# A change to a kernel

A Trainium2 kernel in raw Bass. Each change is traced through the code before it is run; then its result is given, and at the end why.

## The inputs

From the reference program:

~~~python
D_MODEL = 2048
BATCH = 1
SEQ = 512
DEPTH = 1
D_MIX = D_MODEL
D_ATTN = D_MIX // 2
D_CONV = D_MIX - D_ATTN
ATTN_HEAD_DIM = 64
ATTN_VALUE_DIM = 2 * ATTN_HEAD_DIM
N_ATTN_HEADS = D_ATTN // ATTN_VALUE_DIM
QK_COLS = N_ATTN_HEADS * 2 * ATTN_HEAD_DIM
V_COLS = N_ATTN_HEADS * ATTN_VALUE_DIM
GLU_COLS = 2 * D_CONV
D_IN_PROJ = 2 * QK_COLS + V_COLS + GLU_COLS
CONV_WIDTH = 31
QUERY_BLOCK = 128
REL_BUCKETS = 32
REL_MAX_EXACT = REL_BUCKETS // 2
REL_MAX_DISTANCE = 128
PEER_HEADS = 8
PEER_N_KEYS = 128
PEER_N_EXPERTS = PEER_N_KEYS * PEER_N_KEYS
PEER_KEY_DIM = 256
PEER_HALF_DIM = PEER_KEY_DIM // 2
PEER_TOPK = 16
PEER_TOKEN_BLOCK = 128
LN_EPS = 1e-5
DEEPNORM_ALPHA = (2.0 * DEPTH) ** 0.25
DEEPNORM_BETA = (8.0 * DEPTH) ** -0.25
kernel_name = "hybrid_diffattn_conformer_peer_deepnorm"
_drawn_inputs = setup_inputs
def setup_inputs(seed: int = 0) -> dict:
    key = jax.random.key(seed)
    ks = jax.random.split(key, 24)
    f32 = jnp.float32
    nrm = lambda k, shape: jax.random.normal(k, shape, f32)
    L = DEPTH
    return {
        "x": nrm(ks[0], (BATCH, SEQ, D_MODEL)),
        "w_in": nrm(ks[1], (L, D_MODEL, D_IN_PROJ)) * D_MODEL ** -0.5,
        "b_glu": 0.02 * nrm(ks[2], (L, GLU_COLS)),
        "conv_w": nrm(ks[3], (L, CONV_WIDTH, D_CONV)) * CONV_WIDTH ** -0.5,
        "conv_b": 0.02 * nrm(ks[4], (L, D_CONV)),
        "conv_ln_g": 1.0 + 0.02 * nrm(ks[5], (L, D_CONV)),
        "conv_ln_b": 0.02 * nrm(ks[6], (L, D_CONV)),
        "lambda_q1": 0.1 * nrm(ks[7], (L, ATTN_HEAD_DIM)),
        "lambda_k1": 0.1 * nrm(ks[8], (L, ATTN_HEAD_DIM)),
        "lambda_q2": 0.1 * nrm(ks[9], (L, ATTN_HEAD_DIM)),
        "lambda_k2": 0.1 * nrm(ks[10], (L, ATTN_HEAD_DIM)),
        "subln_g": 1.0 + 0.02 * nrm(ks[11], (L, ATTN_VALUE_DIM)),
        "rel_bias": 0.1 * nrm(ks[12], (REL_BUCKETS, N_ATTN_HEADS)),
        "w_out": nrm(ks[13], (L, D_MIX, D_MODEL)) * (D_MIX ** -0.5) * DEEPNORM_BETA,
        "ln1_g": 1.0 + 0.02 * nrm(ks[14], (L, D_MODEL)),
        "ln1_b": 0.02 * nrm(ks[15], (L, D_MODEL)),
        "peer_wq": nrm(ks[16], (L, D_MODEL, PEER_HEADS * PEER_KEY_DIM)) * D_MODEL ** -0.5,
        "peer_keys": nrm(ks[17], (L, PEER_HEADS, 2, PEER_N_KEYS, PEER_HALF_DIM)) * PEER_HALF_DIM ** -0.5,
        "peer_u": nrm(ks[18], (L, PEER_N_EXPERTS, D_MODEL)) * D_MODEL ** -0.5,
        "peer_v": nrm(ks[19], (L, PEER_N_EXPERTS, D_MODEL)) * DEEPNORM_BETA,
        "ln2_g": 1.0 + 0.02 * nrm(ks[20], (L, D_MODEL)),
        "ln2_b": 0.02 * nrm(ks[21], (L, D_MODEL)),
    }
def setup_inputs(seed=0):
    import zlib
    import numpy as np
    out = dict(_drawn_inputs(seed))
    spreads = {}
    factors = {'b_glu': 2.91,
     'conv_ln_g': 2.832,
     'conv_ln_b': 3.117,
     'lambda_q2': 3.453,
     'lambda_k2': 5.172,
     'ln2_g': 8.247,
     'ln2_b': 7.945,
     'lambda_q1': 3.561,
     'lambda_k1': 4.627,
     'subln_g': 2.932}
    for name, (base, spread) in spreads.items():
        noise = np.random.default_rng([zlib.crc32(name.encode()), seed]).standard_normal(out[name].shape)
        drawn = base * np.exp(spread * noise) if base else spread * noise
        out[name] = __import__('jax').numpy.asarray(drawn.astype(out[name].dtype))
    for name, factor in factors.items():
        out[name] = (out[name] * factor).astype(out[name].dtype)
    return out
~~~

## The kernel

This version passes the check below. Parts that the changes do not touch are left out, as marked.

~~~python
import math
from contextlib import ExitStack, contextmanager
import numpy as np
import concourse.bass as bass
from concourse import mybir
from concourse.alu_op_type import AluOpType as ALU
F32 = mybir.dt.float32
F32R = mybir.dt.float32r
BF16 = mybir.dt.bfloat16
U32 = mybir.dt.uint32
ACT = mybir.ActivationFunctionType
AX_X = mybir.AxisListType.X
P = 128
T = 512
TT = T // P
D = 2048
KT = D // P
CB = 512
HEADS = 8
DH = 64
DC = 1024
CT = DC // P
TAPS = 31
BUCKETS = 32
MAX_EXACT = BUCKETS // 2
MAX_DISTANCE = 128
PH = 8
NK = 128
TOPK = 16
HC = 2 * PH
EPS = 1e-5
ALPHA = 2.0 ** 0.25
LAMBDA_INIT = 0.8 - 0.6 * math.exp(-0.3 * 0)
MASKED = -1.0e30
TAKEN = -3.0e38
QK_COLS = HEADS * 2 * DH
V_COL0 = 2 * QK_COLS
GLU_COL0 = V_COL0 + HEADS * 2 * DH
PIECES = 4
LOADS = KT // PIECES
B_QK, B_V, B_OUT, B_WQ, BLOCKS = 4, 8, 10, 14, 18
GROUPS = NK // PIECES
ROUTE_CHUNKS = 6
GATE_CHUNKS = 4
QUADS = P // 4 // GATE_CHUNKS
STORE_CHUNKS = 4
AHEAD = TT * (ROUTE_CHUNKS + GATE_CHUNKS) + STORE_CHUNKS
AHEAD_GROUPS = AHEAD // PIECES
BV = 640
SPAN = T + P - 1
def bucket_ranges():
    out = [[] for _ in range(BUCKETS)]
    for n in range(T):
        b = n
        if n >= MAX_EXACT:
            b = MAX_EXACT + int(math.log(n / MAX_EXACT) / math.log(MAX_DISTANCE / MAX_EXACT) * (BUCKETS - MAX_EXACT))
            b = min(b, BUCKETS - 1)
        out[b].append(n)
    return [(o[0], o[-1]) if o else None for o in out]
class Steps:
    def __init__(self, eng, sem, start=0):
        self.eng, self.sem, self.total = eng, sem, start
    def __call__(self, ins):
        self.total = self.total + 1
        return ins.then_inc(self.sem, 1)
    def wait(self, behind=0):
        self.eng.wait_ge(self.sem, self.total - behind)
    @contextmanager
    def loop(self, start, end, per):
        before = self.total
        with self.eng.Fori(start, end) as i:
            self.total = before + (i - start) * per
            yield i
        self.total = before + (end - start) * per
def layer(nc, x, w_in, b_glu, conv_w, conv_b, conv_ln_g, conv_ln_b, lq1, lk1, lq2, lk2, subln_g,
          rel_bias, w_out, ln1_g, ln1_b, peer_wq, peer_keys, peer_u, peer_v, ln2_g, ln2_b, out):
    bias_rows = nc.dram_tensor("bias_rows", [HEADS, BV], F32, kind="Internal")
    gates = nc.dram_tensor("gates", [NK, NK, T], F32, kind="Internal")
    acts = nc.dram_tensor("acts", [NK, NK, T], F32, kind="Internal")
    scores_d = nc.dram_tensor("scores", [TT, P, HC * NK], F32, kind="Internal")
    resid = nc.dram_tensor("resid", [TT, P, D], F32, kind="Internal")
    top = [16512]
    def place(name, shape, dt, at=None):
        size = int(np.prod(shape[1:])) * {F32: 4, F32R: 4, BF16: 2, U32: 4}[dt]
        if at is None:
            at = top[0]
            top[0] += (size + 31) // 32 * 32
        return nc.alloc_sbuf_tensor_at(name, shape, dt, offset=at), at, at + size
    def fixed(name, shape, dt):
        return place(name, shape, dt)[0]
    actT = fixed("actT", [P, 2, KT, T], F32R)
    raw, RAW, _ = place("raw", [P, 2, PIECES, CB], F32)
    hl, HL, _ = place("hl", [P, PIECES, 2, CB], F32R)
    acc, ACC, _ = place("acc", [P, TT, D], F32)
    ident = fixed("ident", [P, P], F32)
    ones = fixed("ones", [P, P], F32)
# ... lines 97 to 112 left out
    X = top[0]
    END = 229344
    def region(name, shape, dt, at):
        h, _, end = place(name, shape, dt, at)
        assert end <= END, (name, end - END)
        return h, (end + 31) // 32 * 32
    xrow, _ = region("xrow", [P, TT, D], F32, ACC)
# ... lines 120 to 155 left out
    gbuf, e_ = region("gbuf", [P, NK, P], F32, X)
# ... lines 157 to 160 left out
    raw_v, e_ = region("raw_v", [P, 2, PIECES, CB], F32, X)
    gb2, _ = region("gb2", [P, 2, D], F32, X)
    hl_v, e_ = region("hl_v", [P, PIECES, 2, CB], F32R, e_)
# ... lines 164 to 168 left out
    with ctx:
        psum = ctx.enter_context(nc.psum_tensor("psum", [P, 8, CB], F32))
        def sem(name):
            return ctx.enter_context(nc.semaphore(name))
# ... lines 173 to 245 left out
        g_mm = sem("g_mm")
        g_ev = sem("g_ev")
        g_out = [sem(f"g_out{r}") for r in range(4)]
# ... lines 249 to 253 left out
        res_in = sem("res_in")
# ... lines 255 to 259 left out
        ut_lo = sem("ut_lo")
# ... lines 261 to 269 left out
        RT_STEPS = 136
        PARAMS = 11 * 16
        PRODUCTS = ((0, 0), (0, 1), (1, 0))
        def wait_bank(eng, b, c):
            if c < 3:
                eng.wait_ge(bank_done, b * 3 + (c + 1))
            else:
                eng.wait_ge(piece_used, b * KT + (KT + PIECES))
        block = ctx.enter_context(nc.Block())
        @block.sync
        def _(sp):
            for tt in range(TT):
                sp.dma_start(xrow[:, tt, :], x[0, tt * P:(tt + 1) * P, :]).then_inc(x_in[tt], 16)
            def load(n, slot, w, row, col, dst=raw):
                if not (isinstance(n, int) and n < 2):
                    sp.wait_ge(piece_lo, n * PIECES - PIECES)
                src = w[0, bass.ds(row, PIECES * P), bass.ds(col, CB)]
                sp.dma_start(dst[:, slot, :, :], src.rearrange("(j p) c -> p j c", p=P)).then_inc(raw_in[slot], 16)
            def load_block(b, w, col, r0=0):
                for r in range(r0, LOADS):
                    load(b * LOADS + r, r % 2, w, r * PIECES * P, col)
# ... lines 291 to 297 left out
            sp.dma_start(sub_g[:, :], subln_g.rearrange("a p -> p a")).then_inc(par_in, 16)
            for n, v in enumerate((lq1, lk1, lq2, lk2)):
                sp.dma_start(lam_in[:, n, :], bass.AP(v.tensor, v.offset, [[0, P], [1, DH]])).then_inc(par_in, 16)
            sp.dma_start(rel_t[:, :], rel_bias.rearrange("b h -> h b"), allow_slow_non_contiguous=True).then_inc(par_in, 16)
            load(1, 1, w_in, PIECES * P, glu_col[0])
            sp.wait_ge(bv_built, 1)
            sp.dma_start(bias_rows.ap(), bv[:, :]).then_inc(bias_out, 16)
            load_block(0, w_in, glu_col[0], 2)
            for b in range(1, B_QK):
                load_block(b, w_in, glu_col[b])
            sp.wait_ge(bias_out, 16)
            def load_bias(h, slot):
                sp.dma_start(bias_t[:, slot, :],
                             bass.AP(bias_rows, h * BV, [[1, P], [1, T]])).then_inc(bias_in[slot], 16)
# ... lines 312 to 320 left out
            for tt in range(TT):
                sp.dma_start(acc[:, tt, :], x[0, tt * P:(tt + 1) * P, :]).then_inc(x_again, 16)
            with sp.Fori(0, HEADS // 2 - 1) as i:
                for hh in range(2):
                    sp.wait_ge(at_add, i * 8 + (4 * hh + 4))
                    load_bias(i * 2 + (hh + 2), hh)
            sp.wait_ge(at_pv, HEADS * TT + 2)
            for n, v in enumerate((ln1_g, ln1_b)):
                sp.dma_start(gb1[:, n, :], bass.AP(v.tensor, v.offset, [[0, P], [1, D]])).then_inc(gb_in, 16)
            load_block(B_OUT, w_out, 0, 2)
# ... lines 331 to 336 left out
            for tt in range(TT):
                sp.wait_ge(acc_ok, tt + 1)
                sp.dma_start(resid.ap()[tt], acc[:, tt, :]).then_inc(res_st, 16)
            for tt in range(TT):
                sp.wait_ge(sc_ok, 4 * tt + 4)
                sp.dma_start(scores_d.ap()[tt], sc_all[:, tt, :]).then_inc(sc_st, 16)
            sp.wait_ge(sc_st, TT * 16)
            def load_scores(tt):
                sp.dma_start(sc[:, :, :].rearrange("p h n -> p (h n)"), scores_d.ap()[tt]).then_inc(sc_in, 16)
            def load_u(n, slot):
                if not (isinstance(n, int) and n < 2):
                    sp.wait_ge(ut_ps, n * 4 - 4)
                sp.dma_start(u_in[:, slot, :], peer_u[0, bass.ds(n * P, P), :]).then_inc(u_ld[slot], 16)
            def store_acts(n, slot):
                sp.wait_ge(gelu_ok, n + 3)
                sp.dma_start(acts.ap()[bass.ds(n, 1), :, :].rearrange("a j t -> j (a t)"), act_o[:, slot, :]
                             ).then_inc(act_st[slot], 16)
            def load_weights(m, c):
                sp.wait_ge(w_made, m + 1)
                sp.dma_start(gate_in[:, c, :], gates.ap()[bass.ds(m, 1), :, :].rearrange("a j t -> j (a t)")
                             ).then_inc(g_ld[c], 16)
                sp.wait_ge(w_lo, m + 1)
                sp.wait_ge(act_st[c % 2], (m - (c % 2)) * 8 + 32)
                sp.dma_start(act_in[:, c, :], acts.ap()[bass.ds(m, 1), :, :].rearrange("a j t -> j (a t)")
                             ).then_inc(act_ld[c], 16)
            def load_v(g, c):
                load((g + BLOCKS) * LOADS + c, c % 2, peer_v, g * (PIECES * P), c * CB, raw_v)
            for s in range(2):
                sp.sem_inc(act_st[s], 16)
            sp.wait_ge(piece_lo, BLOCKS * KT)
            load_u(0, 0)
            load_u(1, 1)
            load_scores(0)
            n0 = 0
            for tt in range(TT):
                with sp.Fori(0, ROUTE_CHUNKS // 2) as i:
                    for c in range(2):
                        load_u(i * 2 + (n0 + c + 2), c)
                        store_acts(i * 2 + (n0 + c), c)
                n0 += ROUTE_CHUNKS
                if tt + 1 < TT:
                    sp.wait_ge(rt, RT_STEPS * (tt + 1))
                    load_scores(tt + 1)
                with sp.Fori(0, GATE_CHUNKS // 2) as i:
                    for c in range(2):
                        load_u(i * 2 + (n0 + c + 2), c)
                        store_acts(i * 2 + (n0 + c), c)
                n0 += GATE_CHUNKS
                sp.wait_ge(g_ev, 32 * (tt + 1) + 2)
                for r in range(4):
                    i4 = slice(r * NK // 4, (r + 1) * NK // 4)
                    sp.dma_start(gates.ap().rearrange("i j t -> j i t")[:, i4, tt * P:(tt + 1) * P],
                                 gbuf[:, i4, :]).then_inc(g_out[r], 16)
            sp.wait_ge(g_mm, T + 8)
            for tt in range(TT):
                sp.dma_start(acc[:, tt, :], resid.ap()[tt]).then_inc(res_in, 16)
            with sp.Fori(0, STORE_CHUNKS // 2) as i:
                for c in range(2):
                    load_u(i * 2 + (n0 + c + 2), c)
                    store_acts(i * 2 + (n0 + c), c)
            n0 += STORE_CHUNKS
            assert n0 == AHEAD
            for r in range(4):
                sp.wait_ge(g_out[r], TT * 16)
            for c in range(4):
                load_weights(c, c)
            load_v(0, 0)
            load_v(0, 1)
            def group_loads(g, with_u, last_u, last):
                for c in range(4):
                    if c < 2:
                        load_v(g, c + 2)
                    elif not last:
                        load_v(g + 1, c - 2)
                    if not last:
                        load_weights(g * 4 + (4 + c), c)
                    n = g * 4 + (AHEAD + c)
                    if with_u:
                        if not (last_u and c >= 2):
                            load_u(n + 2, c % 2)
                        store_acts(n, c % 2)
            with sp.Fori(0, GROUPS - AHEAD_GROUPS - 1) as g:
                group_loads(g, True, False, False)
            group_loads(GROUPS - AHEAD_GROUPS - 1, True, True, False)
            with sp.Fori(GROUPS - AHEAD_GROUPS, GROUPS - 1) as g:
                group_loads(g, False, False, False)
            group_loads(GROUPS - 1, False, False, True)
            sp.wait_ge(piece_lo, (BLOCKS + GROUPS) * KT)
            for n, v in enumerate((ln2_g, ln2_b)):
                sp.dma_start(gb2[:, n, :], bass.AP(v.tensor, v.offset, [[0, P], [1, D]])).then_inc(ln2_in, 16)
            for tt in range(TT):
                sp.wait_ge(ln_y, TT + tt + 1)
                sp.dma_start(out[0, tt * P:(tt + 1) * P, :], acc[:, tt, :]).then_inc(y_out, 16)
            sp.wait_ge(y_out, TT * 16)
            for s in range(2):
                sp.wait_ge(act_st[s], NK // 2 * 16 + 16)
        @block.gpsimd
        def _(pool):
# ... lines 435 to 448 left out
            pool.wait_ge(consts, 8)
            def lows(p, k0, k1, raw=raw, hl=hl):
                for k in range(k0, k1):
                    slot = k % PIECES
                    pool.wait_ge(piece_hi, p + (k + 1))
                    nc.gpsimd.tensor_tensor(hl[:, slot, 1, :], raw[:, k // PIECES % 2, slot, :],
                                            hl[:, slot, 0, :].bitcast(F32), ALU.subtract).then_inc(piece_lo, 1)
            lows(0, 0, PIECES)
            with pool.Fori(0, B_OUT) as b:
                lows(b * KT, PIECES, KT + PIECES)
            for ct in range(CT):
                pool.wait_ge(cl_hi, ct + 1)
# ... lines 461 to 463 left out
            with pool.Fori(0, HEADS) as h:
                pool.wait_ge(at_log, h * TT + 4)
                for m in range(2):
                    nc.gpsimd.tensor_tensor(qz[:, m, :], qk[:, bass.ds(h, 1), :].rearrange("p a t -> p (a t)"),
                                            bass.AP(map_scale, m, [[2, P], [0, T]]), ALU.mult).then_inc(qz_ok, 1)
            with pool.Fori(B_OUT, BLOCKS - 1) as b:
                lows(b * KT, PIECES, KT + PIECES)
            lows((BLOCKS - 1) * KT, PIECES, KT)
            def u_low(n, kq):
                pool.wait_ge(ut_raw, n * 4 + (kq + 3))
                nc.gpsimd.tensor_tensor(utT[:, kq, 1, :, :], ut_raw_s[:, kq % 2, :, :],
                                        utT[:, kq, 0, :, :].bitcast(F32), ALU.subtract).then_inc(ut_lo, 1)
            with pool.Fori(0, AHEAD) as n:
                for kq in range(4):
                    u_low(n, kq)
            def weight_lows(n, c):
                pool.wait_ge(w_hi, n + 1)
                nc.gpsimd.tensor_tensor(w_hl[:, c, 1, :], act_in[:, c, :], w_hl[:, c, 0, :].bitcast(F32),
                                        ALU.subtract).then_inc(w_lo, 1)
            pool.sem_inc(w_lo, 4)
            lows(BLOCKS * KT, 0, PIECES, raw_v, hl_v)
            for c in range(4):
                weight_lows(c, c)
            with pool.Fori(0, GROUPS - 1) as g:
                lows((g + BLOCKS) * KT, PIECES, KT + PIECES, raw_v, hl_v)
                for c in range(4):
                    weight_lows(g * 4 + (4 + c), c)
            lows((BLOCKS + GROUPS - 1) * KT, PIECES, KT, raw_v, hl_v)
        @block.scalar
        def _(act):
            def highs(p, load0, k0, k1, raw=raw, hl=hl):
                for k in range(k0, k1):
                    slot, rs = k % PIECES, k // PIECES % 2
                    if slot == 0:
                        act.wait_ge(raw_in[rs], load0 * 32 + 16 * (k // PIECES // 2 + 1))
                    act.wait_ge(piece_used, p + (k + 1))
                    nc.scalar.activation(hl[:, slot, 0, :], raw[:, rs, slot, :], ACT.Copy).then_inc(piece_hi, 1)
            def block_highs(b, k0=PIECES, k1=KT + PIECES, raw=raw, hl=hl):
                highs(b * KT, b, k0, k1, raw, hl)
            act.sem_inc(sig_ok, 4)
            act.sem_inc(at_o, 1)
            act.sem_inc(qk_ok, 8)
            act.sem_inc(qp_ok, 8)
            act.sem_inc(g_ev, 2)
            act.sem_inc(gelu_ok, 2)
            block_highs(0, 0, PIECES)
            act.wait_ge(chan_t, 1)
            nc.scalar.activation(chan[:, :, :], psum[:, 7, 0:CT * (TAPS + 5)].rearrange("p (c r) -> p c r", c=CT),
                                 ACT.Copy).then_inc(chan_ok, 1)
            def transposed_highs(base):
                for u in range(TT * 4):
                    tt, kq = u // 4, u % 4
                    act.wait_ge(tr_ps, base + u + 1)
                    nc.scalar.activation(actT[:, 0, 4 * kq:4 * kq + 4, tt * P:(tt + 1) * P],
                                         psum[:, u % 4, :].rearrange("p (k t) -> p k t", k=4),
                                         ACT.Copy).then_inc(tr_hi, 1)
# ... lines 520 to 523 left out
            with act.Fori(0, 2) as j:
                block_highs(j * 2)
                act.wait_ge(glu_ok, j * 4 + 4)
                for c in range(4):
                    wait_bank(act, j * 2, c)
                    nc.scalar.activation(sig[:, c, :], psum[:, c, :], ACT.Sigmoid,
                                         bias=chan[:, bass.ds(j * 4 + c, 1), TAPS + 4:TAPS + 5].rearrange("p a b -> p (a b)")
                                         ).then_inc(sig_ok, 1)
                block_highs(j * 2 + 1)
            with act.Fori(0, 2) as i:
                for half in range(2):
                    block_highs(i * 2 + (B_QK + half))
                    for c in range(4):
                        wait_bank(act, i * 2 + (B_QK + half), c)
# ... lines 538 to 544 left out
            for half in range(2):
                block_highs(B_V + half)
                if half == 0:
                    for c in range(4):
# ... lines 549 to 564 left out
            def exps(s, t):
                act.wait_ge(at_max, s + 1)
                for m in range(2):
                    e = ex[:, t % 2, m, 0:(t + 1) * P]
                    nc.scalar.activation(e, e, ACT.Exp, bias=neg_max[:, t % 2, m:m + 1],
                                         accum_out=esum[:, t % 2, m:m + 1]).then_inc(at_exp, 1)
            def keep_head(h):
                act.wait_ge(at_pv, h * TT + (TT + 2))
                act.wait_ge(at_o, h + 1)
                o = qk[:, bass.ds(h, 1), :].rearrange("p a t -> p (a t)")
                nc.scalar.activation(o, psum[:, 6, :], ACT.Copy)
                for t in range(TT):
                    last = nc.scalar.activation(junk[:, t, :], psum[:, 6, t * P:(t + 1) * P], ACT.Square,
                                                accum_out=ms[:, bass.ds(h * TT + t, 1)])
                last.then_inc(at_o, 1)
            def attention_heads(h, last):
                for k in range(2 * TT):
                    s, t = h * TT + k, k % TT
                    if not (last and k == 2 * TT - 1):
                        exps(s + 1, (t + 1) % TT)
                    act.wait_ge(at_tr, s + 2)
                    act.wait_ge(at_pv, s + 1)
                    nc.scalar.activation(pT[:, t % 2, 0:(t + 1) * P], psum[:, 4 + t % 2, 0:(t + 1) * P],
                                         ACT.Copy).then_inc(at_pt, 1)
                    if k == TT:
                        keep_head(h)
                keep_head(h + 1)
# ... lines 592 to 606 left out
            for tt in range(TT):
                nc.scalar.activation(acc[:, tt, :], acc[:, tt, :], ACT.Copy, scale=ALPHA).then_inc(acc_ok, 1)
            for r in range(4):
                act.wait_ge(keys_t, r + 1)
                nc.scalar.activation(keysT[:, 4 * r:4 * r + 4, :], psum[:, 4 + r, :].rearrange("p (k n) -> p k n", k=4),
                                     ACT.Copy).then_inc(keys_ok, 1)
            for b in range(B_WQ, BLOCKS):
                half = b % 2
                block_highs(b, PIECES, KT + PIECES if b + 1 < BLOCKS else KT)
                for c in range(4):
                    wait_bank(act, b, c)
                    nc.scalar.activation(qp[:, 4 * (b - B_WQ) + c, :], psum[:, 4 * half + c, :], ACT.Copy).then_inc(qp_ok, 1)
            act.wait_ge(res_st, TT * 16)
            for tt in range(TT):
                for r in range(4):
                    act.wait_ge(sc_ps, 4 * tt + r + 1)
                    nc.scalar.activation(sc_all[:, tt, 4 * r * NK:4 * (r + 1) * NK],
                                         psum[:, 4 * (tt % 2) + r, :], ACT.Copy).then_inc(sc_ok, 1)
            def u_high(n, kq, keep_raw):
                squares = psum[:, 4 + kq % 2, :].rearrange("p (k e) -> p k e", k=4)
                act.wait_ge(ut_ps, n * 4 + (kq + 1))
                act.wait_ge(ut_used, n * 4 + (kq + 1))
                nc.scalar.activation(utT[:, kq, 0, :, :], squares, ACT.Copy).then_inc(ut_hi, 1)
                if keep_raw:
                    act.wait_ge(ut_lo, n * 4 + (kq + 1))
                    nc.scalar.activation(ut_raw_s[:, kq % 2, :, :], squares, ACT.Copy).then_inc(ut_raw, 1)
            def gelu(n, c):
                act.wait_ge(ut_used, n * 4 + 8)
                act.wait_ge(act_st[c % 2], (n - (c % 2)) * 8 + 16)
                nc.scalar.activation(act_o[:, c % 2, :], psum[:, 6 + c % 2, :], ACT.Gelu).then_inc(gelu_ok, 1)
            def weight_highs(m, c):
                act.wait_ge(w_made, m + 5)
                if not (isinstance(m, int) and m < 4):
                    act.wait_ge(piece_used, m * 4 - 3 * c + (BLOCKS * KT - 16 + 12 + 1 + PIECES))
                nc.scalar.activation(w_hl[:, c, 0, :], act_in[:, c, :], ACT.Copy).then_inc(w_hi, 1)
            def keep_gates(quad, tt, b):
                act.wait_ge(g_mm, quad * 4 + (tt * P + 12))
                nc.scalar.activation(gbuf[:, :, bass.ds(quad * 4, 4)].rearrange("p i t -> p t i"),
                                     psum[:, b, :].rearrange("p (t i) -> p t i", t=4), ACT.Copy).then_inc(g_ev, 1)
            u_high(0, 0, True)
            u_high(0, 1, True)
            def plain_chunks(n0, count, last):
                def pair(i, end):
                    for c in range(2):
                        n = i * 2 + (n0 + c)
                        u_high(n, 2, True)
                        u_high(n, 3, True)
                        for kq in range(2):
                            u_high(n + 1, kq, not (end and c))
                        gelu(n, c)
                if last:
                    with act.Fori(0, count // 2 - 1) as i:
                        pair(i, False)
                    pair(count // 2 - 1, True)
                else:
                    with act.Fori(0, count // 2) as i:
                        pair(i, False)
            n0 = 0
            for tt in range(TT):
                plain_chunks(n0, ROUTE_CHUNKS - 2, False)
                act.wait_ge(rt, RT_STEPS * tt + 123)
                nc.scalar.activation(ij[:, 2, :], ij[:, 2, :], ACT.Exp).then_inc(g_exp, 1)
                plain_chunks(n0 + ROUTE_CHUNKS - 2, 2, False)
                n0 += ROUTE_CHUNKS
                if tt:
                    for r in range(4):
                        act.wait_ge(g_out[r], 16 * tt)
                with act.Fori(0, GATE_CHUNKS // 2) as i:
                    for c in range(2):
                        n = i * 2 + (n0 + c)
                        for part in range(4):
                            for b in range(2):
                                keep_gates(i * (2 * QUADS) + (c * QUADS + 2 * part + b), tt, b)
                            if part < 2:
                                u_high(n, 2 + part, True)
                            if part == 2:
                                gelu(n, c)
                        u_high(n + 1, 0, True)
                        u_high(n + 1, 1, True)
                n0 += GATE_CHUNKS
            plain_chunks(n0, STORE_CHUNKS, True)
            for r in range(4):
                act.wait_ge(g_out[r], TT * 16)
            block_highs(BLOCKS, 0, PIECES, raw_v, hl_v)
            for c in range(4):
                weight_highs(c, c)
            def expert_group(g, with_u, last_u):
                for c in range(4):
                    n = g * 4 + (AHEAD + c)
                    k0 = PIECES * c
                    if c:
                        block_highs(g + BLOCKS, k0, k0 + 1, raw_v, hl_v)
                    if with_u:
                        u_high(n, 2, False)
                    if c:
                        block_highs(g + BLOCKS, k0 + 1, k0 + 2, raw_v, hl_v)
                    if with_u:
                        u_high(n, 3, False)
                    if c:
                        block_highs(g + BLOCKS, k0 + 2, k0 + 4, raw_v, hl_v)
                    if with_u:
                        if not (last_u and c == 3):
                            u_high(n + 1, 0, False)
                            u_high(n + 1, 1, False)
                        gelu(n, c)
                block_highs(g + BLOCKS, KT, KT + PIECES, raw_v, hl_v)
                for c in range(4):
                    weight_highs(g * 4 + (4 + c), c)
            with act.Fori(0, GROUPS - AHEAD_GROUPS - 1) as g:
                expert_group(g, True, False)
            expert_group(GROUPS - AHEAD_GROUPS - 1, True, True)
            with act.Fori(GROUPS - AHEAD_GROUPS, GROUPS - 1) as g:
                expert_group(g, False, False)
            block_highs(BLOCKS + GROUPS - 1, PIECES, KT, raw_v, hl_v)
            act.wait_ge(ln_stat, 40)
            nc.scalar.activation(ln_rstd[:, :, :], ln_mv[:, :, 1:2], ACT.Sqrt, bias=EPS).then_inc(ln_std, 1)
        @block.tensor
        def _(pe):
            pe.sem_inc(piece_used, PIECES)
            pe.sem_inc(at_tr, 1)
            pe.sem_inc(at_pv, 2)
            pe.sem_inc(at_log, 4)
            pe.sem_inc(g_mm, 8)
            pe.sem_inc(ut_used, 4)
            pe.wait_ge(consts, 8)
            pe.wait_ge(par_in, PARAMS)
            for ct in range(CT):
                last = nc.tensor.transpose(psum[:, 7, ct * (TAPS + 5):(ct + 1) * (TAPS + 5)],
                                           rows[:, ct * P:(ct + 1) * P], ident[0:TAPS + 5, 0:TAPS + 5])
            last.then_inc(chan_t, 1)
            def transposes(base, src, ready):
                for u in range(TT * 4):
                    tt, kq = u // 4, u % 4
                    if kq == 0:
                        ready(tt)
                    if base + u >= 4:
                        pe.wait_ge(tr_lo, base + u - 3)
                    for kk in range(4):
                        last = nc.tensor.transpose(psum[:, u % 4, kk * P:(kk + 1) * P],
                                                   src[:, tt, (4 * kq + kk) * P:(4 * kq + kk + 1) * P], ident[:, :])
                    last.then_inc(tr_ps, 1)
            transposes(0, xrow, lambda tt: pe.wait_ge(x_in[tt], 16))
            def column_block(b, first_bank, weights_stationary):
                for k in range(KT):
                    slot = k % PIECES
                    pe.wait_ge(piece_lo, b * KT + (k + 1))
                    for c in range(4):
                        for n, (wi, ai) in enumerate(PRODUCTS):
                            w = hl[:, slot, wi, :]
                            a = actT[:, ai, k, :]
                            if weights_stationary:
                                lhsT, rhs = w[:, c * P:(c + 1) * P], a
                            else:
                                lhsT, rhs = a[:, c * P:(c + 1) * P], w
                            last = nc.tensor.matmul(psum[:, first_bank + c, :], lhsT, rhs,
                                                    start=(k == 0 and n == 0), stop=(k == KT - 1 and n == 2))
                        if k == KT - 1 and c < 3:
                            last.then_inc(bank_done, 1)
                    last.then_inc(piece_used, 1)
# ... lines 766 to 792 left out
            def logits(h, s, t):
                if t == 0:
                    pe.wait_ge(qz_ok, h * 2 + 2)
                pe.wait_ge(at_add, s)
                for m in range(2):
                    last = nc.tensor.matmul(psum[:, 2 * (t % 2) + m, 0:(t + 1) * P], qz[:, m, t * P:(t + 1) * P],
                                            qk[:, bass.ds(h + HEADS, 1), 0:(t + 1) * P].rearrange("p a t -> p (a t)"),
                                            start=True, stop=True)
                last.then_inc(at_log, 1)
            def values(h, s, t):
                pe.wait_ge(at_pt, s + 1)
                if t == 0:
                    pe.wait_ge(at_o, h + 1)
                for j in range(t + 1):
                    last = nc.tensor.matmul(psum[:, 6, t * P:(t + 1) * P], pT[:, t % 2, j * P:(j + 1) * P],
                                            vN[:, j, bass.ds(h * P, P)], start=j == 0, stop=j == t)
                last.then_inc(at_pv, 1)
# ... lines 810 to 836 left out
            with pe.Fori(0, 2) as i:
# ... lines 838 to 840 left out
                column_block(i * 2 + (B_OUT + 1), 4, False)
            transposes(16, acc, lambda tt: pe.wait_ge(ln_y, tt + 1))
            pe.wait_ge(keys_ld, 16)
            for r in range(4):
# ... lines 845 to 864 left out
            def pick_transposes(tt):
                pe.wait_ge(rt, RT_STEPS * tt + 135)
                for n in range(3):
                    last = nc.tensor.transpose(psum[:, 2, n * P:(n + 1) * P], ij[:, n, :], ident[:, :])
                last.then_inc(pick_t, 1)
            def gate_tables(quad, tt, b):
                pe.wait_ge(hot_ok, quad + (tt * 32 + 1))
                pe.wait_ge(g_ev, quad + (tt * 32 + 1))
                for t in range(4):
                    nc.tensor.matmul(psum[:, b, t * P:(t + 1) * P], hot[:, b, 0, t, :], hot[:, b, 1, t, :],
                                     start=True, stop=True).then_inc(g_mm, 1)
            def u_transposes(n, c, kq, freed=ut_raw):
                if kq == 0:
                    pe.wait_ge(u_ld[c % 2], n_loads(n, c))
                pe.wait_ge(freed, n * 4 + (kq + 1))
                for kk in range(4):
                    last = nc.tensor.transpose(psum[:, 4 + kq % 2, kk * P:(kk + 1) * P],
                                               u_in[:, c % 2, (4 * kq + kk) * P:(4 * kq + kk + 1) * P], ident[:, :])
                last.then_inc(ut_ps, 1)
            def n_loads(n, c):
                return (n - (c % 2)) * 8 + 16
            def u_products(n, c, kq):
                pe.wait_ge(ut_lo, n * 4 + (kq + 3))
                if kq == 0:
                    pe.wait_ge(gelu_ok, n + 1)
                for kk in range(4):
                    for m, (ui, ai) in enumerate(PRODUCTS):
                        last = nc.tensor.matmul(psum[:, 6 + c % 2, :], utT[:, kq, ui, kk, :], actT[:, ai, 4 * kq + kk, :],
                                                start=(kq == 0 and kk == 0 and m == 0),
                                                stop=(kq == 3 and kk == 3 and m == 2))
                last.then_inc(ut_used, 1)
            def u_chunk(n, c, last=False, tables=None, freed=ut_raw, freed_next=ut_raw):
                u_products(n, c, 0)
                if tables:
                    tables(0)
                u_transposes(n, c, 2, freed)
                u_products(n, c, 1)
                if tables:
                    tables(1)
                u_transposes(n, c, 3, freed)
                u_products(n, c, 2)
                if tables:
                    tables(2)
                u_products(n, c, 3)
                if tables:
                    tables(3)
                if not last:
                    u_transposes(n + 1, (c + 1) % 4, 0, freed_next)
                    u_transposes(n + 1, (c + 1) % 4, 1, freed_next)
            def v_stage(g, c):
                for j in range(PIECES):
                    pe.wait_ge(piece_lo, (g + BLOCKS) * KT + (c * PIECES + j + 1))
                    if c == 0:
                        pe.wait_ge(w_lo, g * 4 + (j + 5))
                    for tt in range(TT):
                        if j == 0:
                            pe.wait_ge(v_added, (g * 4 + c) * 4 + (tt + 1))
                        for m, (wi, vi) in enumerate(PRODUCTS):
                            last = nc.tensor.matmul(psum[:, tt, :], w_hl[:, j, wi, tt * P:(tt + 1) * P], hl_v[:, j, vi, :],
                                                    start=(j == 0 and m == 0), stop=(j == PIECES - 1 and m == 2))
                        if j == PIECES - 1 and tt < TT - 1:
                            last.then_inc(v_ready, 1)
                    last.then_inc(piece_used, 1)
            u_transposes(0, 0, 0)
            u_transposes(0, 0, 1)
            n0 = 0
            for tt in range(TT):
                with pe.Fori(0, ROUTE_CHUNKS // 2) as i:
                    for c in range(2):
                        u_chunk(i * 2 + (n0 + c), c)
                n0 += ROUTE_CHUNKS
                pick_transposes(tt)
                with pe.Fori(0, GATE_CHUNKS // 2) as i:
                    for c in range(2):
                        def tables(part):
                            for b in range(2):
                                gate_tables(i * (2 * QUADS) + (c * QUADS + 2 * part + b), tt, b)
                        u_chunk(i * 2 + (n0 + c), c, tables=tables)
                n0 += GATE_CHUNKS
            with pe.Fori(0, STORE_CHUNKS // 2) as i:
                for c in range(2):
                    u_chunk(i * 2 + (n0 + c), c)
            with pe.Fori(0, GROUPS - AHEAD_GROUPS - 1) as g:
                for c in range(4):
                    u_chunk(g * 4 + (AHEAD + c), c, freed=ut_lo, freed_next=ut_lo)
                    v_stage(g, c)
            g = GROUPS - AHEAD_GROUPS - 1
            for c in range(4):
                u_chunk(g * 4 + AHEAD + c, c, last=c == 3, freed=ut_lo, freed_next=ut_lo)
                v_stage(g, c)
            with pe.Fori(GROUPS - AHEAD_GROUPS, GROUPS) as g:
# ... lines 956 to 958 left out
        def _(dve):
            dve.sem_inc(glu_ok, 4)
            dve.sem_inc(conv_step, 1)
            dve.sem_inc(out_ok, 8)
            dve.sem_inc(ut_lo, 2)
            dve.sem_inc(ut_raw, 2)
            dve.sem_inc(w_made, 4)
# ... lines 966 to 968 left out
            nc.vector.tensor_copy(bv[:, P - 1:P - 1 + MAX_EXACT], rel_t[:, 0:MAX_EXACT])
            for b, span in enumerate(bucket_ranges()):
                if b >= MAX_EXACT and span:
                    n = span[1] - span[0] + 1
# ... lines 973 to 977 left out
            nc.vector.reduce_sum(lam_s[:, :], lam_pr[:, :, :], AX_X).then_inc(lam_step, 1)
            nc.vector.tensor_scalar(sub_g[:, :], sub_g[:, :], 1.0 - LAMBDA_INIT, None, ALU.mult)
            def transposed_lows(base):
                for u in range(TT * 4):
                    tt, kq = u // 4, u % 4
                    at = (slice(None), slice(4 * kq, 4 * kq + 4), slice(tt * P, (tt + 1) * P))
                    dve.wait_ge(tr_hi, base + u + 1)
                    nc.vector.tensor_tensor(actT[:, 1, at[1], at[2]], psum[:, u % 4, :].rearrange("p (k t) -> p k t", k=4),
                                            actT[:, 0, at[1], at[2]].bitcast(F32), ALU.subtract).then_inc(tr_lo, 1)
# ... lines 987 to 990 left out
            dve.wait_ge(lam_step, 3)
            nc.vector.tensor_scalar(neg_lam[:, :], neg_lam[:, :], -LAMBDA_INIT, None, ALU.add).then_inc(lam_step, 1)
            dve.wait_ge(lam_step, 4)
            dve.wait_ge(chan_ok, 1)
# ... lines 995 to 1026 left out
            def add_bias(i, s, t, slot):
                n = (t + 1) * P
                if t == 0:
                    dve.wait_ge(bias_in[slot], i * 16 + 16)
                dve.wait_ge(at_log, s + 5)
                if not (isinstance(s, int) and s == 0):
                    dve.wait_ge(at_tr, s)
                row = bass.AP(bias_t, slot * T + n - 1, [[2 * T, P], [0, 2], [-1, n]])
                nc.vector.tensor_tensor(ex[:, t % 2, :, 0:n], psum[:, 2 * (t % 2):2 * (t % 2) + 2, 0:n], row,
                                        ALU.add).then_inc(at_add, 1)
            def maxima(s, t):
                dve.wait_ge(at_add, s + 1)
                nc.vector.tensor_reduce(neg_max[:, t % 2, :], ex[:, t % 2, :, 0:(t + 1) * P], AX_X, ALU.max,
                                        negate=True).then_inc(at_max, 1)
# ... lines 1041 to 1068 left out
            def head_scale(h):
                o = qk[:, h, :].rearrange("p (t d) -> p t d", t=TT)
                r = bass.AP(ms, h * TT, [[HEADS * TT, P], [1, TT], [0, P]])
                nc.vector.tensor_tensor(o, o, r, ALU.mult).then_inc(fin_n, 1)
# ... lines 1073 to 1080 left out
            with dve.Fori(0, 2) as i:
                for half in range(2):
# ... lines 1083 to 1088 left out
                    for tt in range(TT):
                        dve.wait_ge(out_ok, i * 8 + (4 * half + tt + 1 + 8))
                        nc.vector.bn_stats(ln_stats[:, tt, bass.ds(i * 2 + half, 1), :].rearrange("p a s -> p (a s)"),
                                           acc[:, tt, cols]).then_inc(ln_stat, 1)
            def layer_norm(which, gb, gb_sem):
                dve.wait_ge(ln_stat, 20 * which + 16)
# ... lines 1095 to 1126 left out
            def route_tile(tt):
                dve.wait_ge(sc_in, tt * 16 + 16)
                top16(sc, sc2, top_v, top_i, HC)
                route.wait()
                first = bass.AP(top_v, 0, [[HC * TOPK, P], [2 * TOPK, PH], [1, TOPK], [0, TOPK]])
                second = bass.AP(top_v, TOPK, [[HC * TOPK, P], [2 * TOPK, PH], [0, TOPK], [1, TOPK]])
                route(nc.vector.tensor_tensor(cand[:, :, :].rearrange("p h (a b) -> p h a b", a=TOPK), first, second, ALU.add))
                route.wait()
                top16(cand, spare3, best_v, best_c, PH)
# ... lines 1136 to 1138 left out
                route(nc.vector.tensor_tensor(ij[:, 2, :].rearrange("p (h k) -> p h k", h=PH), best_v[:, :, :], head_max,
                                              ALU.subtract))
                route(nc.vector.tensor_scalar(pick_u[:, 0, :, :], best_c[:, :, :], 4, None, ALU.logical_shift_right))
                route(nc.vector.tensor_scalar(pick_u[:, 1, :, :], best_c[:, :, :], 15, None, ALU.bitwise_and))
                route.wait()
                route(nc.vector.tensor_copy(pick_f[:, :, :, :], pick_u[:, :, :, :]))
# ... lines 1145 to 1163 left out
            def hot_rows(quad, tt, b):
                dve.wait_ge(g_mm, quad * 4 + (tt * P + 4))
                i_row = bass.AP(iota_row, 0, [[P, P], [0, 4], [1, P]])
                j_of = bass.AP(picks, quad * 4 + P, [[3 * P, P], [1, 4], [0, P]])
                nc.vector.tensor_tensor(hot[:, b, 0, :, :], i_row, j_of, ALU.is_equal)
                for t in range(4):
                    at = bass.ds(quad * 4 + t, 1)
                    last = nc.vector.tensor_scalar(hot[:, b, 1, t, :], iota_row[:, :], picks[:, 0, at], picks[:, 2, at],
                                                   ALU.is_equal, ALU.mult)
                last.then_inc(hot_ok, 1)
            for tt in range(TT):
                route_tile(tt)
                assert route.total == RT_STEPS * (tt + 1)
                route.wait()
                with dve.Fori(0, P // 8) as i:
                    for b in range(2):
                        hot_rows(i * 2 + b, tt, b)
            def u_low(n, kq):
                dve.wait_ge(ut_hi, n * 4 + (kq + 1))
                nc.vector.tensor_tensor(utT[:, kq, 1, :, :], psum[:, 4 + kq % 2, :].rearrange("p (k e) -> p k e", k=4),
                                        utT[:, kq, 0, :, :].bitcast(F32), ALU.subtract).then_inc(ut_lo, 1)
            def gate(m, c):
                dve.wait_ge(act_ld[c], m * 4 + (16 - 4 * c))
                dve.wait_ge(g_ld[c], m * 4 + (16 - 4 * c))
                nc.vector.tensor_tensor(act_in[:, c, :], act_in[:, c, :], gate_in[:, c, :], ALU.mult).then_inc(w_made, 1)
            def accumulate(g, c):
                for tt in range(TT):
                    v = g * 4 + c
                    if tt < TT - 1:
                        dve.wait_ge(v_ready, v * 3 + (tt + 1))
                    else:
                        dve.wait_ge(piece_used, v * PIECES + (BLOCKS * KT + 2 * PIECES))
                    a = acc[:, tt, c * CB:(c + 1) * CB]
                    nc.vector.tensor_tensor(a, a, psum[:, tt, :], ALU.add).then_inc(v_added, 1)
            u_low(AHEAD, 0)
            u_low(AHEAD, 1)
            for c in range(4):
                gate(c, c)
            dve.wait_ge(res_in, TT * 16)
            def expert_group(g, with_u, last_u):
                for c in range(4):
                    n = g * 4 + (AHEAD + c)
                    if with_u:
                        u_low(n, 2)
                        u_low(n, 3)
                        if not (last_u and c == 3):
                            u_low(n + 1, 0)
                            u_low(n + 1, 1)
                    gate(g * 4 + (4 + c), c)
                    accumulate(g, c)
            with dve.Fori(0, GROUPS - AHEAD_GROUPS - 1) as g:
                expert_group(g, True, False)
            expert_group(GROUPS - AHEAD_GROUPS - 1, True, True)
            with dve.Fori(GROUPS - AHEAD_GROUPS, GROUPS - 1) as g:
                expert_group(g, False, False)
            for c in range(4):
                accumulate(GROUPS - 1, c)
                for tt in range(TT):
                    dve.wait_ge(v_added, (GROUPS * 4 - 4 + c) * 4 + tt + 1 + 4)
                    nc.vector.bn_stats(ln_stats[:, tt, c, :], acc[:, tt, c * CB:(c + 1) * CB]).then_inc(ln_stat, 1)
            layer_norm(1, gb2, ln2_in)
_INS = ["x", "w_in", "b_glu", "conv_w", "conv_b", "conv_ln_g", "conv_ln_b", "lambda_q1", "lambda_k1", "lambda_q2",
        "lambda_k2", "subln_g", "rel_bias", "w_out", "ln1_g", "ln1_b", "peer_wq", "peer_keys", "peer_u", "peer_v",
        "ln2_g", "ln2_b"]
def kernel(**inputs):
# ... lines 1229 to 1232 left out
    for name in _INS:
        a = np.ascontiguousarray(inputs[name])
        arrays[f"in_{name}"] = a
        args.append(nc.dram_tensor(f"in_{name}", a.shape, mybir.dt.from_np(a.dtype), kind="ExternalInput").ap())
    out = nc.dram_tensor("out", (1, T, D), F32, kind="ExternalOutput").ap()
# ... lines 1238 to 1241 left out
~~~

## The check

Each version is built for the chip and then run in the instruction-level simulator with its race detector on. The run must end, and the outputs must be finite and agree with the reference within bounds. A version can fail by a data race, a semaphore race, a deadlock, NaN or inf, wrong values, a read of memory that it has not written, or a refusal by the build. The simulator fills memory that was never written with NaN and refuses most reads of bytes that still belong to an earlier tile. The race detector takes semaphore waits and drains, with what follows from them, as order. Queue order serves between TensorE's matmuls and transposes, except in the row-tile case below; on another engine it does not order a compute instruction's write after an earlier compute instruction's read, whatever the distance. It also counts as data races, when nothing orders them, two engines on one PSUM bank and 32-partition quadrant, reads included; two matmuls from different row tiles of one tiling mode into one bank and quadrant; and two Pool instructions in which different Q7 cores both read or both write the same 16 partitions, the cores being counted from each operand's start partition. A wait on an engine's compute instruction covers its earlier compute instructions. Most reads of SBUF or PSUM bytes last written under another tensor's name are refused, padding included.

## Change 1, to the kernel above

~~~diff
--- before.py
+++ after.py
@@ -43,7 +43,7 @@
 ROUTE_CHUNKS = 6
 GATE_CHUNKS = 4
 QUADS = P // 4 // GATE_CHUNKS
-STORE_CHUNKS = 4
+STORE_CHUNKS = 8
 AHEAD = TT * (ROUTE_CHUNKS + GATE_CHUNKS) + STORE_CHUNKS
 AHEAD_GROUPS = AHEAD // PIECES
 BV = 640
@@ -367,41 +367,43 @@
             load_u(0, 0)
             load_u(1, 1)
             load_scores(0)
-            n0 = 0
-            for tt in range(TT):
-                with sp.Fori(0, ROUTE_CHUNKS // 2) as i:
+            def chunk_io(n0, count, stored=None):
+                first = 0
+                if stored is not None:
+                    first = 4
+                    sp.wait_ge(g_ev, 32 * (stored + 1) + 2)
+                    for n, r in enumerate((0, 3, 1, 2)):
+                        load_u(n0 + n + 2, n % 2)
+                        i4 = slice(r * NK // 4, (r + 1) * NK // 4)
+                        sp.dma_start(gates.ap().rearrange("i j t -> j i t")[:, i4, stored * P:(stored + 1) * P],
+                                     gbuf[:, i4, :]).then_inc(g_out[r], 16)
+                        store_acts(n0 + n, n % 2)
+                with sp.Fori(first // 2, count // 2) as i:
                     for c in range(2):
                         load_u(i * 2 + (n0 + c + 2), c)
                         store_acts(i * 2 + (n0 + c), c)
+            n0 = 0
+            for tt in range(TT):
+                chunk_io(n0, ROUTE_CHUNKS, tt - 1 if tt else None)
                 n0 += ROUTE_CHUNKS
                 if tt + 1 < TT:
                     sp.wait_ge(rt, RT_STEPS * (tt + 1))
                     load_scores(tt + 1)
-                with sp.Fori(0, GATE_CHUNKS // 2) as i:
-                    for c in range(2):
-                        load_u(i * 2 + (n0 + c + 2), c)
-                        store_acts(i * 2 + (n0 + c), c)
+                chunk_io(n0, GATE_CHUNKS)
                 n0 += GATE_CHUNKS
-                sp.wait_ge(g_ev, 32 * (tt + 1) + 2)
-                for r in range(4):
-                    i4 = slice(r * NK // 4, (r + 1) * NK // 4)
-                    sp.dma_start(gates.ap().rearrange("i j t -> j i t")[:, i4, tt * P:(tt + 1) * P],
-                                 gbuf[:, i4, :]).then_inc(g_out[r], 16)
-            sp.wait_ge(g_mm, T + 8)
+            chunk_io(n0, STORE_CHUNKS, TT - 1)
+            n0 += STORE_CHUNKS
+            assert n0 == AHEAD
+            sp.wait_ge(g_out[0], TT * 16)
+            load_v(0, 0)
+            load_v(0, 1)
+            sp.wait_ge(g_out[3], TT * 16)
+            for c in range(4):
+                load_weights(c, c)
             for tt in range(TT):
                 sp.dma_start(acc[:, tt, :], resid.ap()[tt]).then_inc(res_in, 16)
-            with sp.Fori(0, STORE_CHUNKS // 2) as i:
-                for c in range(2):
-                    load_u(i * 2 + (n0 + c + 2), c)
-                    store_acts(i * 2 + (n0 + c), c)
-            n0 += STORE_CHUNKS
-            assert n0 == AHEAD
-            for r in range(4):
+            for r in range(1, 3):
                 sp.wait_ge(g_out[r], TT * 16)
-            for c in range(4):
-                load_weights(c, c)
-            load_v(0, 0)
-            load_v(0, 1)
             def group_loads(g, with_u, last_u, last):
                 for c in range(4):
                     if c < 2:
@@ -485,8 +487,9 @@
             for c in range(4):
                 weight_lows(c, c)
             with pool.Fori(0, GROUPS - 1) as g:
-                lows((g + BLOCKS) * KT, PIECES, KT + PIECES, raw_v, hl_v)
+                lows((g + BLOCKS) * KT, PIECES, KT, raw_v, hl_v)
                 for c in range(4):
+                    lows((g + BLOCKS) * KT, KT + c, KT + c + 1, raw_v, hl_v)
                     weight_lows(g * 4 + (4 + c), c)
             lows((BLOCKS + GROUPS - 1) * KT, PIECES, KT, raw_v, hl_v)
         @block.scalar
@@ -677,17 +680,13 @@
                         for part in range(4):
                             for b in range(2):
                                 keep_gates(i * (2 * QUADS) + (c * QUADS + 2 * part + b), tt, b)
-                            if part < 2:
-                                u_high(n, 2 + part, True)
-                            if part == 2:
-                                gelu(n, c)
-                        u_high(n + 1, 0, True)
-                        u_high(n + 1, 1, True)
+                            u_high(n + part // 2, (2 + part) % 4, True)
+                        gelu(n, c)
                 n0 += GATE_CHUNKS
             plain_chunks(n0, STORE_CHUNKS, True)
-            for r in range(4):
-                act.wait_ge(g_out[r], TT * 16)
+            act.wait_ge(g_out[1], TT * 16)
             block_highs(BLOCKS, 0, PIECES, raw_v, hl_v)
+            act.wait_ge(g_out[2], TT * 16)
             for c in range(4):
                 weight_highs(c, c)
             def expert_group(g, with_u, last_u):
@@ -709,8 +708,8 @@
                             u_high(n + 1, 0, False)
                             u_high(n + 1, 1, False)
                         gelu(n, c)
-                block_highs(g + BLOCKS, KT, KT + PIECES, raw_v, hl_v)
                 for c in range(4):
+                    block_highs(g + BLOCKS, KT + c, KT + c + 1, raw_v, hl_v)
                     weight_highs(g * 4 + (4 + c), c)
             with act.Fori(0, GROUPS - AHEAD_GROUPS - 1) as g:
                 expert_group(g, True, False)
@@ -905,11 +904,12 @@
                 u_products(n, c, 2)
                 if tables:
                     tables(2)
+                if not last:
+                    u_transposes(n + 1, (c + 1) % 4, 0, freed_next)
                 u_products(n, c, 3)
                 if tables:
                     tables(3)
                 if not last:
-                    u_transposes(n + 1, (c + 1) % 4, 0, freed_next)
                     u_transposes(n + 1, (c + 1) % 4, 1, freed_next)
             def v_stage(g, c):
                 for j in range(PIECES):
@@ -1195,6 +1195,7 @@
                         dve.wait_ge(piece_used, v * PIECES + (BLOCKS * KT + 2 * PIECES))
                     a = acc[:, tt, c * CB:(c + 1) * CB]
                     nc.vector.tensor_tensor(a, a, psum[:, tt, :], ALU.add).then_inc(v_added, 1)
+            dve.wait_ge(ut_lo, AHEAD * 4 + 2)
             u_low(AHEAD, 0)
             u_low(AHEAD, 1)
             for c in range(4):
~~~

### Trace

1. Hunks in order.
 - `STORE_CHUNKS` goes 4 to 8, which moves `AHEAD` and `AHEAD_GROUPS`.
 - SP: `chunk_io` spreads the four `gates` stores from `gbuf` over the next chunks. The `g_mm` wait goes, the order of `load_v`, `load_weights` and the `acc` loads changes, and `g_out` waits are split.
 - Pool: the last four `lows` of a group interleave with `weight_lows`.
 - Act: gate-phase order of `keep_gates`, `u_high` and `gelu`; `g_out[1]` and `g_out[2]` waits; `block_highs` interleaved with `weight_highs`.
 - PE: `u_transposes(n + 1, ..., 0)` (bank 4) moves before `u_products(n, c, 3)`.
 - DVE: new wait on `ut_lo`.

2. Constants. `AHEAD` = 4*10 + 8 = 48, `AHEAD_GROUPS` = 12. The with-u groups are g = 0..19, so n = 4g + 48 + c ends at 127. The last group omits loads for c >= 2; its c = 0, 1 load 126 and 127. Slot parity holds because 48 is even. SP, Act and PE take all store counts from `STORE_CHUNKS`; Pool loops to `AHEAD`. The counts agree.

3. `chunk_io` by hand. With n0 = 10, stored = 0, the unrolled part loads chunks 12..15 and stores acts 10..13; `Fori(2, 3)` then covers 14 and 15, loading 16 and 17. For n0 = 40, stored = 3, the unrolled part covers 40..43 and `Fori(2, 4)` covers 44..47, loading up to 49. The first expert group loads 50. No chunk is skipped or doubled.

4. Can SP's `g_ev >= 32 * (stored + 1) + 2` starve the chunks it needs? Tile 0's last gate chunk is n = 9, whose PE work also transposes chunk 10. Chunks 10 and 11 were loaded by the preceding `load_u(i * 2 + (n0 + c + 2), c)`. SP has already stored acts 9. Nothing later is needed for g_ev to reach 34.

5. Is `gbuf` overwritten before its delayed store? Before the gate phase of tile tt, Act still waits on every `g_out[r]` for 16*tt. The stores of tile tt-1 are issued among the first four route chunks of tile tt, each needing only `g_ev`, `ut_ps` and `gelu` counts that are reached before that wait. So neither a race nor a cycle forms. Two increments of one `g_out[r]` are never in flight together, since tile tt's store follows the `g_ev` of a phase that Act opened after the full count.

6. The removed wait `sp.wait_ge(g_mm, T + 8)` guarded the `acc` loads. Does something replace it? `chunk_io(..., TT - 1)` waits g_ev >= 130, i.e. all 128 `keep_gates` plus 2. The last one has quad 31, tt 3, and waited g_mm >= 124 + 384 + 12 = 520 = T + 8. The order follows through Act, and the loads now come later still.

7. Overlay of `gbuf` at X. A quarter is 32*128*4 = 16384 bytes. `raw_v` takes 2*4*512*4 = 16384, exactly quarter 0, and SP waits `g_out[0]` before `load_v`. `hl_v` starts at `e_`, X + 16384, and fills quarter 1; Act waits `g_out[1]` before `block_highs(BLOCKS, 0, PIECES, ...)`, and Pool follows by `piece_hi`. `w_hl`, `act_in` and `gate_in` are placed in lines left out. The waits fit `w_hl` (4*2*512*4 = 16384) in quarter 2, and the other two (8192 each) in quarter 3. That placement cannot be confirmed and is not guessed at.

8. `load_weights(c, c)` now runs before quarters 1 and 2 are known stored. Which DRAM rows does it read? `bass.ds(m, 1)` with m = 0..3, in rows 0..31 of `gates`, written by r = 0 alone, and `g_out[0] >= 64` was waited for. SP waits for r = 1 and 2 before `group_loads`. Its w_made and w_lo thresholds are at most 4, met by the initial increments. `load_v(0, 0)` and `load_v(0, 1)` need piece_lo 284 and 288, already covered by `BLOCKS * KT` = 288.

9. PE's moved transpose for (n+1, 0) writes bank 4, last used by (n, 2). It waits ut_raw >= 4n + 5; ut_raw is 2 + (4n + 3) after `u_high(n, 2, True)`, so both Act reads of the bank are done. In the expert part ut_lo >= 4n + 5 means DVE's `u_low(n, 2)` finished. The preceding `u_products(n, c, 2)` already waits ut_lo >= 4n + 5, so no new dependency can cycle. Chunk n+1's load waits only ut_ps 4n and was issued before `store_acts` of chunk n-1.

10. What does the move allow Act to do earlier? `u_high(n + 1, 0)` writes `utT[:, 0, 0]` after ut_used >= 4n + 5, which is 4 + 4n + 1, products (n, 0) complete. Those products waited for the Pool low of (n, 0), so the Pool reader is finished too. `ut_raw_s` slot 0 is guarded by ut_lo >= 4n + 5, Pool's (n, 2).

11. At the handover, can Pool and DVE both raise `ut_lo` unordered? After the move, `ut_hi` for (48, 0) no longer implies Pool finished (47, 3). The new wait is `AHEAD * 4 + 2` = 194, and the initial 2 plus Pool's 192 is 194. DVE's first increment thus comes after Pool's last. Pool needs ut_raw up to 47*4 + 3 + 3 = 194, and the initial 2 plus Act's 192 is 194. The wait is reachable without DVE.

12. Gate phase on Act. Parts 0..3 now give u_high (n,2), (n,3), (n+1,0), (n+1,1), then `gelu(n)`. PE issues products 0, tables 0, T(n,2), products 1, tables 1, T(n,3), products 2, tables 2, T(n+1,0), products 3, tables 3, T(n+1,1).
 - Part 2's u_high needs T(n+1,0), which stands before products 3.
 - Part 3's `keep_gates` needs tables 3, behind products 3, which need Pool's (n,3) after Act's part 1.
 - Tables 3 need g_ev for part 2's quads, already kept.
 - `gelu(n)` needs products 3. The PE wait in products (n+1, 0) is gelu_ok >= n + 2, met by chunk n-1.
 Each engine's order matches the other's, first and last chunk alike.

13. Expert interleave. Act's high at k = 16 + c waits piece_used >= (g+18)*16 + 17 + c = 16g + 305 + c. `weight_highs` with m = 4g + 4 + c waits 4m - 3c + 289 = 16g + 305 + c, the same value, reached when piece c of `v_stage(g, 3)` is done. At g = 0, c = 0 that is 305 = 4 + 288 + 13. Raw slot 0 is awaited at k = 16, where `slot == 0`.

14. Cycle test for that interleave. w_made m + 5 comes from `gate(m, c)` before DVE's `accumulate(g, c)`; its loads need w_lo m + 1, the previous group's lows. `load_v(g + 1, 0)` and `(g + 1, 1)` need lows only through k = 11 and k = 15, which Pool does in `lows(..., PIECES, KT, ...)`. Pool then takes low, weight low per c, matching Act's high, weight high. `v_stage(g, 3)` needs none of these highs and lows of the next group. For middle g the same formulas hold, and the final group keeps its separate `KT` end.

15. `acc` loads after `load_weights`: DVE waits res_in 64 before the first `accumulate`, while its `gate` calls need only act_ld and g_ld. The loads come before SP's remaining `g_out` waits, whose stores are already issued, so they always arrive.

16. Weighing. No printed count or order fails. The riskiest new access is the early load into the old `gbuf` bytes; `sp.wait_ge(g_out[0], TT * 16)` closes it for `raw_v`, `act.wait_ge(g_out[1], TT * 16)` for `hl_v`. The remainder rests on the unseen placement of `w_hl`, `act_in` and `gate_in`; a misplacement there could be a data race. The forecast is a pass.

Verdict before the run: it passes the check (chance of passing: 87 in 100).

### Result

The version passed the check.

## Why change 1 passed

A near version failed with a semaphore race:

~~~text
SemaphoreRace: DVE (I-14438) increments semaphore 203:ut_lo from 178 to 179 and is not ordered after PE (I-10811)'s wait for it >= 178, which can be met by Pool (I-1669) (incremented it to 178) and also by this update: on hardware the wait may pass after either.
~~~

From that version to this one (the hunks that bear on the fault; 2 others are left out):

~~~diff
--- before.py
+++ after.py
@@ -1195,4 +1196,5 @@
                     a = acc[:, tt, c * CB:(c + 1) * CB]
                     nc.vector.tensor_tensor(a, a, psum[:, tt, :], ALU.add).then_inc(v_added, 1)
+            dve.wait_ge(ut_lo, AHEAD * 4 + 2)
             u_low(AHEAD, 0)
             u_low(AHEAD, 1)
~~~

The easiest break was `ut_lo`, which Pool raises through chunk `AHEAD` - 1 and DVE raises from `u_low(AHEAD, 0)` on. PE issues `u_transposes(n + 1, (c + 1) % 4, 0, freed_next)` before `u_products(n, c, 3)`. So `ut_hi` for the first DVE chunk can arrive while PE still has to wait for Pool's last low.

The line that keeps it right is `dve.wait_ge(ut_lo, AHEAD * 4 + 2)`. With `AHEAD` = 48 it waits for 194, the initial 2 plus Pool's 192. DVE can then raise the count only after Pool's last increment, so only Pool can meet PE's last wait of that phase, 47*4 + 3 + 3 = 194.

The message's counts fit a near version with `AHEAD` = 44, as `STORE_CHUNKS = 4` gives; that line is not in the printed hunk, so this is inferred. PE's wait for (43, 3) is 172 + 6 = 178, Pool's last low brings 2 + 176 = 178, and DVE's first brings 179. These are the message's numbers. It lacks the DVE wait; that it already has the moved transposes is inferred, since with the old order PE's wait would come before DVE's first increment.

The deciding rule is the message's: a wait may not be one that another engine's update can also meet when that update is ordered neither after the wait nor after the increments that the wait counted. In the kernel before the change, the transposes for (n + 1, 0) stood behind `u_products(n, c, 3)` and its wait, which ordered DVE's first increment after it.

On a chip. No chip run of this version is shown, and a pass in the simulator leaves that open.

The trace in hindsight. Step 11 decided it: it names the moved transpose, sees that `ut_hi` for (48, 0) no longer implies Pool's (47, 3), and closes this with 194 = 2 + 192. It speaks of the two raisers and does not name PE's wait for 194, which is the wait the message is about in its 178 form.

Step 7 rested on the left-out placement of `w_hl`, `act_in` and `gate_in`. The pass settles, for the checker, that doubt about quarters 2 and 3, and the cycle questions of steps 4, 12 and 14.

To carry over. When work on PE is moved ahead of a semaphore wait, and that semaphore passes from one raising engine to another, check that the second engine's first increment is still ordered after the first engine's last one or after the wait that this one meets, with the count recomputed from the constants.
